# Depthwise-convolution matmul chunks gathered into the first step of the attention pipeline, with their Toeplitz loads, PSUM evictions and the convolution store moved to match

A Trainium2 kernel in raw Bass, reviewed for correctness before it was run.

## The reference

~~~python
import jax, jax.numpy as jnp
from jax import lax
import numpy as np
D_MODEL = 1024
BATCH = 1
SEQ = 2048
DEPTH = 1
DEC_BATCH = 8
DEC_SEQ = 1
PAST_LEN = 16384
PAGE_SIZE = 128
N_HEADS = 8
N_KV_HEADS = 2
HEAD_DIM = 64
Q_GROUP = N_HEADS // N_KV_HEADS
ATTN_DIM = N_HEADS * HEAD_DIM
KV_DIM = N_KV_HEADS * HEAD_DIM
WINDOW = 128
ATTN_BLOCK = WINDOW
ROPE_THETA = 10000.0
ATTN_SCALE = HEAD_DIM ** -0.5
CONV_CH = D_MODEL - ATTN_DIM
CONV_WIDTH = 31
MIX_DIM = ATTN_DIM + CONV_CH
IN_DIM = ATTN_DIM + 2 * KV_DIM + 2 * CONV_CH
N_GROUPS = 4
EXPERTS_PER_GROUP = 8
N_EXPERTS = N_GROUPS * EXPERTS_PER_GROUP
TOP_K_IN_GROUP = 2
D_FF_EXPERT = 256
DISPATCH_BLOCK = 128
LN_EPS = 1e-5
NEG_INF = -1e30
ALPHA = (2.0 * DEPTH) ** 0.25
BETA = (8.0 * DEPTH) ** -0.25
kernel_name = "hymba_swa_sink_conformer_hiermoe_step"
def layer_norm(x, g, b):
    xf = x.astype(jnp.float32)
    mu = jnp.mean(xf, axis=-1, keepdims=True)
    var = jnp.mean(jnp.square(xf - mu), axis=-1, keepdims=True)
    y = (xf - mu) * lax.rsqrt(var + LN_EPS) * g.astype(jnp.float32) + b.astype(jnp.float32)
    return y.astype(x.dtype)
def rope(x, pos):
    half = HEAD_DIM // 2
    inv = ROPE_THETA ** (-jnp.arange(half, dtype=jnp.float32) / half)
    ang = pos.astype(jnp.float32)[:, None] * inv
    cos = jnp.cos(ang)[:, None, :]
    sin = jnp.sin(ang)[:, None, :]
    x1 = x[..., :half].astype(jnp.float32)
    x2 = x[..., half:].astype(jnp.float32)
    return jnp.concatenate([x1 * cos - x2 * sin, x2 * cos + x1 * sin], axis=-1).astype(x.dtype)
def window_mask(qpos, kpos):
    d = qpos[..., :, None] - kpos[..., None, :]
    return (d >= 0) & (d < WINDOW) & (kpos[..., None, :] >= 0)
def attend(q, k, v, mask, sinks):
    s = jnp.einsum('...qkgd,...skd->...kgqs', q, k).astype(jnp.float32) * ATTN_SCALE
    s = jnp.where(mask, s, NEG_INF)
    sink = jnp.broadcast_to(sinks.astype(jnp.float32).reshape(N_KV_HEADS, Q_GROUP, 1, 1), s.shape[:-1] + (1,))
    p = jax.nn.softmax(jnp.concatenate([s, sink], axis=-1), axis=-1)[..., :-1]
    return jnp.einsum('...kgqs,...skd->...qkgd', p.astype(v.dtype), v)
def banded_window_attention(q, k, v, sinks):
    b, t = q.shape[0], q.shape[1]
    nblk = t // ATTN_BLOCK
    qb = q.reshape(b, nblk, ATTN_BLOCK, N_KV_HEADS, Q_GROUP, HEAD_DIM)
    def band(z):
        zp = jnp.pad(z, ((0, 0), (ATTN_BLOCK, 0), (0, 0), (0, 0)))
        zp = zp.reshape(b, nblk + 1, ATTN_BLOCK, N_KV_HEADS, HEAD_DIM)
        return jnp.concatenate([zp[:, :-1], zp[:, 1:]], axis=2)
    qpos = jnp.arange(t).reshape(nblk, ATTN_BLOCK)
    kp_all = jnp.arange(-ATTN_BLOCK, t).reshape(nblk + 1, ATTN_BLOCK)
    kpos = jnp.concatenate([kp_all[:-1], kp_all[1:]], axis=-1)
    mask = window_mask(qpos, kpos)
    out = attend(qb, band(k), band(v), mask[:, None, None], sinks)
    return out.reshape(b, t, ATTN_DIM)
def cached_window_attention(q, keys, vals, pos, sinks):
    b, t = q.shape[0], q.shape[1]
    kpos = pos[0] - WINDOW + jnp.arange(WINDOW + t)
    mask = window_mask(pos, kpos)
    out = attend(q, keys, vals, mask[None, None, None], sinks)
    return out.reshape(b, t, ATTN_DIM)
def depthwise_causal_conv(u_ext, w, bias):
    y = lax.conv_general_dilated(u_ext, w[:, None, :].astype(u_ext.dtype), window_strides=(1,),
                                 padding='VALID', dimension_numbers=('NWC', 'WIO', 'NWC'),
                                 feature_group_count=CONV_CH)
    return y + bias
def hier_moe(x2d, w_rg, w_re, w1, w3, w2):
    n = x2d.shape[0]
    lg = jnp.einsum('nd,dg->ng', x2d, w_rg).astype(jnp.float32)
    p_group = jax.nn.softmax(lg, axis=-1)
    g_idx = jnp.argmax(lg, axis=-1)
    p_g = jnp.take_along_axis(p_group, g_idx[:, None], axis=-1)[:, 0]
    le = jnp.einsum('nd,dge->nge', x2d, w_re).astype(jnp.float32)
    le_sel = jnp.take_along_axis(le, g_idx[:, None, None], axis=1)[:, 0]
    top_v, top_i = lax.top_k(le_sel, TOP_K_IN_GROUP)
    gate = p_g[:, None] * jax.nn.softmax(top_v, axis=-1)
    expert = g_idx[:, None] * EXPERTS_PER_GROUP + top_i
    nk = n * TOP_K_IN_GROUP
    e_flat = expert.reshape(-1)
    tok = jnp.arange(nk) // TOP_K_IN_GROUP
    counts = jnp.zeros((N_EXPERTS,), jnp.int32).at[e_flat].add(1)
    padded = (counts + DISPATCH_BLOCK - 1) // DISPATCH_BLOCK * DISPATCH_BLOCK
    pad_end = jnp.cumsum(padded)
    pad_start = pad_end - padded
    start = jnp.cumsum(counts) - counts
    order = jnp.argsort(e_flat, stable=True)
    e_sorted = e_flat[order]
    dest_sorted = pad_start[e_sorted] + (jnp.arange(nk) - start[e_sorted])
    dest = jnp.zeros((nk,), jnp.int32).at[order].set(dest_sorted.astype(jnp.int32))
    n_blocks = (nk + DISPATCH_BLOCK - 1) // DISPATCH_BLOCK + N_EXPERTS
    xbuf = jnp.zeros((n_blocks * DISPATCH_BLOCK, x2d.shape[1]), x2d.dtype).at[dest].set(x2d[tok])
    block_expert = jnp.clip(jnp.searchsorted(pad_end, jnp.arange(n_blocks) * DISPATCH_BLOCK, side='right'),
                            0, N_EXPERTS - 1)
    def run_block(args):
        xb, e = args
        h = jax.nn.silu(xb @ w1[e]) * (xb @ w3[e])
        return h @ w2[e]
    ybuf = lax.map(run_block, (xbuf.reshape(n_blocks, DISPATCH_BLOCK, -1), block_expert))
    y = ybuf.reshape(n_blocks * DISPATCH_BLOCK, -1)[dest].reshape(n, TOP_K_IN_GROUP, -1)
    return jnp.einsum('nk,nkd->nd', gate.astype(x2d.dtype), y)
def decoder_layer(x, pos, prev_k, prev_v, conv_prefix, w_in, b_in, sinks, conv_w, conv_b,
                  ln_conv_g, ln_conv_b, w_out, b_out, ln1_g, ln1_b, w_rg, w_re, w1, w3, w2,
                  ln2_g, ln2_b):
    nb, t, _ = x.shape
    proj = jnp.einsum('btd,de->bte', x, w_in) + b_in
    q, k, v, ca, cg = jnp.split(proj, [ATTN_DIM, ATTN_DIM + KV_DIM, ATTN_DIM + 2 * KV_DIM,
                                       ATTN_DIM + 2 * KV_DIM + CONV_CH], axis=-1)
    q = rope(q.reshape(nb, t, N_HEADS, HEAD_DIM), pos).reshape(nb, t, N_KV_HEADS, Q_GROUP, HEAD_DIM)
    k = rope(k.reshape(nb, t, N_KV_HEADS, HEAD_DIM), pos)
    v = v.reshape(nb, t, N_KV_HEADS, HEAD_DIM)
    if prev_k is None:
        attn = banded_window_attention(q, k, v, sinks)
        keys, vals = k, v
    else:
        keys = jnp.concatenate([prev_k, k], axis=1)
        vals = jnp.concatenate([prev_v, v], axis=1)
        attn = cached_window_attention(q, keys, vals, pos, sinks)
    new_k = keys[:, -WINDOW:]
    new_v = vals[:, -WINDOW:]
    u = ca * jax.nn.sigmoid(cg)
    u_ext = jnp.concatenate([conv_prefix, u], axis=1)
    conv = jax.nn.silu(layer_norm(depthwise_causal_conv(u_ext, conv_w, conv_b), ln_conv_g, ln_conv_b))
    new_conv = u_ext[:, -(CONV_WIDTH - 1):]
    mix = jnp.einsum('bte,ed->btd', jnp.concatenate([attn, conv], axis=-1), w_out) + b_out
    h = layer_norm(ALPHA * x + mix, ln1_g, ln1_b)
    f = hier_moe(h.reshape(nb * t, D_MODEL), w_rg, w_re, w1, w3, w2).reshape(nb, t, D_MODEL)
    y = layer_norm(ALPHA * h + f, ln2_g, ln2_b)
    return y, new_k, new_v, new_conv
def setup_inputs(seed: int = 0) -> dict:
    key = jax.random.key(seed)
    ks = jax.random.split(key, 24)
    def nrm(k, shape, scale):
        return jax.random.normal(k, shape, jnp.float32) * scale
    col_scale = jnp.ones((IN_DIM,), jnp.float32).at[ATTN_DIM + KV_DIM:ATTN_DIM + 2 * KV_DIM].set(BETA)
    return {
        "x_prompt": nrm(ks[0], (BATCH, SEQ, D_MODEL), 1.0),
        "x_sample": nrm(ks[1], (DEC_BATCH, DEC_SEQ, D_MODEL), 1.0),
        "cache_k": nrm(ks[2], (DEPTH, DEC_BATCH, WINDOW, N_KV_HEADS, HEAD_DIM), 1.0),
        "cache_v": nrm(ks[3], (DEPTH, DEC_BATCH, WINDOW, N_KV_HEADS, HEAD_DIM), 0.5),
        "state_conv": nrm(ks[4], (DEPTH, DEC_BATCH, CONV_WIDTH - 1, CONV_CH), 0.5),
        "w_in": nrm(ks[5], (DEPTH, D_MODEL, IN_DIM), D_MODEL ** -0.5) * col_scale,
        "b_in": nrm(ks[6], (DEPTH, IN_DIM), 0.02),
        "sinks": nrm(ks[7], (DEPTH, N_HEADS), 1.0),
        "conv_w": nrm(ks[8], (DEPTH, CONV_WIDTH, CONV_CH), CONV_WIDTH ** -0.5),
        "conv_b": nrm(ks[9], (DEPTH, CONV_CH), 0.02),
        "ln_conv_g": 1.0 + nrm(ks[10], (DEPTH, CONV_CH), 0.05),
        "ln_conv_b": nrm(ks[11], (DEPTH, CONV_CH), 0.02),
        "w_out": nrm(ks[12], (DEPTH, MIX_DIM, D_MODEL), MIX_DIM ** -0.5) * BETA,
        "b_out": nrm(ks[13], (DEPTH, D_MODEL), 0.02),
        "ln1_g": 1.0 + nrm(ks[14], (DEPTH, D_MODEL), 0.05),
        "ln1_b": nrm(ks[15], (DEPTH, D_MODEL), 0.02),
        "w_router_group": nrm(ks[16], (DEPTH, D_MODEL, N_GROUPS), D_MODEL ** -0.5),
        "w_router_expert": nrm(ks[17], (DEPTH, D_MODEL, N_GROUPS, EXPERTS_PER_GROUP), D_MODEL ** -0.5),
        "w1": nrm(ks[18], (DEPTH, N_EXPERTS, D_MODEL, D_FF_EXPERT), D_MODEL ** -0.5),
        "w3": nrm(ks[19], (DEPTH, N_EXPERTS, D_MODEL, D_FF_EXPERT), D_MODEL ** -0.5),
        "w2": nrm(ks[20], (DEPTH, N_EXPERTS, D_FF_EXPERT, D_MODEL), D_FF_EXPERT ** -0.5) * BETA,
        "ln2_g": 1.0 + nrm(ks[21], (DEPTH, D_MODEL), 0.05),
        "ln2_b": nrm(ks[22], (DEPTH, D_MODEL), 0.02),
    }
def reference(x_prompt, x_sample, cache_k, cache_v, state_conv, w_in, b_in, sinks, conv_w, conv_b,
              ln_conv_g, ln_conv_b, w_out, b_out, ln1_g, ln1_b, w_router_group, w_router_expert,
              w1, w3, w2, ln2_g, ln2_b):
    pos_p = jnp.arange(x_prompt.shape[1])
    pos_s = PAST_LEN + jnp.arange(x_sample.shape[1])
    zero_prefix = jnp.zeros((x_prompt.shape[0], CONV_WIDTH - 1, CONV_CH), x_prompt.dtype)
    yp, ys = x_prompt, x_sample
    kp_l, vp_l, cp_l, ks_l, vs_l, cs_l = [], [], [], [], [], []
    for l in range(DEPTH):
        params = (w_in[l], b_in[l], sinks[l], conv_w[l], conv_b[l], ln_conv_g[l], ln_conv_b[l],
                  w_out[l], b_out[l], ln1_g[l], ln1_b[l], w_router_group[l], w_router_expert[l],
                  w1[l], w3[l], w2[l], ln2_g[l], ln2_b[l])
        yp, kp, vp, cp = decoder_layer(yp, pos_p, None, None, zero_prefix, *params)
        ys, k_s, v_s, c_s = decoder_layer(ys, pos_s, cache_k[l], cache_v[l], state_conv[l], *params)
        kp_l.append(kp); vp_l.append(vp); cp_l.append(cp)
        ks_l.append(k_s); vs_l.append(v_s); cs_l.append(c_s)
    new_k_prompt = jnp.stack(kp_l)
    new_v_prompt = jnp.stack(vp_l)
    new_conv_prompt = jnp.stack(cp_l)
    new_k_sample = jnp.stack(ks_l)
    new_v_sample = jnp.stack(vs_l)
    new_conv_sample = jnp.stack(cs_l)
    return (yp, ys, new_k_prompt, new_v_prompt, new_conv_prompt, new_k_sample, new_v_sample, new_conv_sample)
_drawn_inputs = setup_inputs
def setup_inputs(seed=0):
    import zlib
    import numpy as np
    out = dict(_drawn_inputs(seed))
    spreads = {}
    factors = {'sinks': 59.807,
     'conv_b': 4.322,
     'ln_conv_g': 3.164,
     'ln_conv_b': 7.161,
     'ln2_b': 2.834,
     'b_out': 3.217}
    for name, (base, spread) in spreads.items():
        noise = np.random.default_rng([zlib.crc32(name.encode()), seed]).standard_normal(out[name].shape)
        drawn = base * np.exp(spread * noise) if base else spread * noise
        out[name] = __import__('jax').numpy.asarray(drawn.astype(out[name].dtype))
    for name, factor in factors.items():
        out[name] = (out[name] * factor).astype(out[name].dtype)
    return out
~~~

## The kernel before

This version passed the check below.

Parts that the change does not touch are left out, as marked.

~~~python
from contextlib import ExitStack
import numpy as np
import concourse.bass as bass
from concourse import mybir
F32 = mybir.dt.float32
I32 = mybir.dt.int32
U32 = mybir.dt.uint32
ALU = mybir.AluOpType
ACT = mybir.ActivationFunctionType
AX = mybir.AxisListType.X
P = 128
D = 1024
SEQ = 2048
DEC = 8
HEADS, KVH, HD = 8, 2, 64
G = HEADS // KVH
HALF = HD // 2
AD = HEADS * HD
KVD = KVH * HD
WIN = 128
CH = D - AD
TAPS = 31
IN = AD + 2 * KVD + 2 * CH
NG, EPG = 4, 8
NE = NG * EPG
FF = 256
EPS = 1e-5
ALPHA = 2.0 ** 0.25
SCALE = HD ** -0.5
NEG = -1e30
PAST = 16384
QKV = AD + 2 * KVD
KD = D // P
CC = CH // P
NT = SEQ // P
TOK = SEQ + DEC
PAIRS = 2 * TOK
NB = (PAIRS + NE * (P - 1)) // P
RING = 3
WR = 4
WCOLS = 2 * KD * FF + 2 * D
WINS = SEQ // 32
SPAN = 32 + TAPS - 1
CHUNKS = 16
MAXC = -(-TOK // P)
NBT = 64
assert NB <= NBT
UN = 6
CAP = MAXC * P
# ... lines 50 to 55 left out
NCONST = _n
# ... lines 57 to 83 left out
def laid_out(inputs):
# ... lines 85 to 102 left out
    got["cw"] = per_channel.reshape(TAPS + 3, CC, P).transpose(2, 1, 0).reshape(P, CC * (TAPS + 3))
    toe = np.zeros((CHUNKS, P, 8, 2, 2, 32), np.float32)
    channel = np.arange(CH).reshape(2, 2, CHUNKS, 8)
    for c in range(2):
        for i in range(32):
            toe[:, c * SPAN + i:c * SPAN + i + TAPS, :, :, c, i] = got["conv_w"][:, channel[c]].transpose(2, 0, 3, 1)
            toe[:, 2 * SPAN + c, :, :, c, i] = got["conv_b"][0][channel[c]].transpose(1, 2, 0)
    got["toe"] = toe.reshape(CHUNKS, P, 1024)
    wr = np.concatenate([got.pop("w_router_group"), got.pop("w_router_expert")], 1)
    got["wr"] = wr.reshape(P, KD * (NG + NE))
# ... lines 113 to 122 left out
SEMS = """const_in params_in wc_in0 wc_in1 wc_in2 wqkv_in w_out_in xt_in0 xt_in1 g_init ln1_in pad_in
pe_x c_ev sig_ok u_ok u_st ug_in toe_in0 toe_in1
pe_q q_ev kv_ev rope_q rope_k pe_T T_ev pe_scA pe_scB scA_ev scB_ev nmA_ok nmB_ok expA_ok expB_ok pA_ok pB_ok
pe_fA pe_fB ptA_ev ptB_ev pe_vB at_ev at_st pe_cv cv_ev cvd_st0 cvd_st1
cn_in0 cn_in1 am_in0 am_in1 xr_in0 xr_in1 bx_ok xb_ok cstat_ok cnm_ok z_ev pe_z zl_ok zs_ok mix_ok
pe_o0 pe_o1 o0_ev o1_ev lstat_ok lrs_ok dg_ok lz_ok h_ok h_out0 h_out1 pe_hT hT_ev pe_ro ro_ev ro_nm ro_e1 ro_d ro_e2
# ... lines 129 to 134 left out
def layer(nc, a, o, scratch):
    with ExitStack() as ctx:
        s = {n: ctx.enter_context(nc.semaphore(n)) for n in SEMS}
        def sb(name, cols, dt=F32, rows=P):
            return ctx.enter_context(nc.sbuf_tensor(name, [rows, cols], dt))
# ... lines 140 to 147 left out
        w_conv = view(big[:, 24576:32768], k=KD, n=2 * CH)
        conv_sb = view(big[:, 24576:32768], w=WINS, n=P)
        w_out = view(big[:, 0:8192], k=KD, n=D)
        wmem = big[:, 8192:32768]
# ... lines 152 to 154 left out
        C = {n: const[:, x:y] for n, (x, y) in _c.items()}
# ... lines 156 to 186 left out
        V = [take(KVD) for _ in range(3)]
# ... lines 188 to 215 left out
        NROW = DEC * (TAPS - 1) // 2
# ... lines 217 to 231 left out
        bank_T = ctx.enter_context(nc.psum_tensor("bank_T", [P, 1024], F32))
        bank_S = ctx.enter_context(nc.psum_tensor("bank_S", [P, 1024], F32))
        P0 = ctx.enter_context(nc.psum_tensor("P0", [P, 512], F32))
        P1 = ctx.enter_context(nc.psum_tensor("P1", [P, 512], F32))
        M0 = ctx.enter_context(nc.psum_tensor("M0", [P, 512], F32))
        M1 = ctx.enter_context(nc.psum_tensor("M1", [P, 512], F32))
        T8 = view(bank_T[:, :], k=KD, t=P)
        CA, CG = (P0, M0), (P1, M1)
        OUT = ((P0[:, :], P1[:, :]), (bank_S[:, 0:512], bank_S[:, 512:]))
        UP = [P0, P1, M1]
# ... lines 242 to 265 left out
        RSTD = ((0, 1), (1, 3), (3, 7), (7, 12), (12, NT + 1))
# ... lines 267 to 269 left out
        CONV_IN = list(range(NT + 1))
        QKV_IN = [NT] + list(range(NT))
        OUT_IN = [NT] + list(range(NT))
        LOADS = CONV_IN + QKV_IN
        STEPS = NT + 3
# ... lines 275 to 285 left out
        def _(sp):
# ... lines 287 to 290 left out
                    sp.dma_start(xT[load % 2][:, 0:KD * DEC], a["xt_sample"]).then_inc(s[f"xt_in{load % 2}"], 16)
                else:
                    sp.dma_start(xT[load % 2], a["xt_prompt"][tile]).then_inc(s[f"xt_in{load % 2}"], 16)
            def load_w_conv(piece, k0, k1):
                src = a["w_conv"].rearrange("p (k n) -> p k n", k=KD)[:, k0:k1, :]
                sp.dma_start(w_conv[:, k0:k1, :], src).then_inc(s[f"wc_in{piece}"], 16)
            def gather_windows(t):
                sp.wait_ge(s["u_st"], 16 * (t + 1))
                for c in range(2):
                    cols = slice(c * 256, (c + 1) * 256)
                    near = u_dram[P * t:P * (t + 1), cols].rearrange("(w j) p -> j w p", j=32)
                    far = u_dram[P * t + 32:P * (t + 1) + 32, cols].rearrange("(w j) p -> j w p", j=32)
                    sp.dma_start(ug[c * SPAN:c * SPAN + 32, 4 * t:4 * t + 4, :], near).then_inc(s["ug_in"], 16)
                    sp.dma_start(ug[c * SPAN + 32:(c + 1) * SPAN, 4 * t:4 * t + 4, :],
                                 far[0:SPAN - 32]).then_inc(s["ug_in"], 16)
            def load_toe(chunk):
                after(sp, s["pe_cv"], chunk - 2)
                sp.dma_start(big[:, 22528 + 1024 * (chunk % 2):22528 + 1024 * (chunk % 2 + 1)],
                             a["toe"][chunk]).then_inc(s[f"toe_in{chunk % 2}"], 16)
            load_xT(0)
            load_w_conv(0, 0, 2)
            load_w_conv(1, 2, 5)
            load_xT(1)
            load_w_conv(2, 5, KD)
            sp.dma_start(u_dram[0:TAPS - 1, :], a["zeros"][0:TAPS - 1, 0:CH]).then_inc(s["pad_in"], 16)
            sp.dma_start(w_qkv, a["w_qkv"].rearrange("p (k n) -> p k n", k=KD)).then_inc(s["wqkv_in"], 16)
            sp.dma_start(slots_dram, a["slots"]).then_inc(s["slots_in"], 16)
            for rows in (h_dram, acc_dram):
                sp.dma_start(rows[TOK:TOK + P, :], a["zeros"]).then_inc(s["dummy_out"], 16)
            sp.dma_start(u_dram[TAPS - 1 + SEQ:, :], a["zeros"][0:2, 0:CH]).then_inc(s["dummy_out"], 16)
            for src, dst in (("cache_k", "new_k_sample"), ("cache_v", "new_v_sample")):
                sp.dma_start(o[dst][:, 0:WIN - 1, :], a[src][:, 1:WIN, :]).then_inc(s["s_kc"], 16)
            sp.dma_start(o["new_conv_sample"][:, 0:TAPS - 2, :], a["state_conv"][:, 1:TAPS - 1, :]).then_inc(s["s_kc"], 16)
            for i, tile in enumerate(CONV_IN):
                load_xT(i + 2)
                if i == 1:
                    sp.wait_ge(s["g_init"], 1)
                    sp.wait_ge(s["pad_in"], 16)
                if i >= 1:
                    gather_windows(i - 1)
                after(sp, s["u_ok"], i)
                if tile < NT:
                    sp.dma_start(u_dram[TAPS - 1 + P * tile:TAPS - 1 + P * (tile + 1), :], u[i % 2]).then_inc(s["u_st"], 16)
                else:
                    sp.dma_start(o["new_conv_sample"][:, TAPS - 2, :], u[i % 2][0:DEC, :]).then_inc(s["s_row"], 16)
                if tile == NT - 1:
                    sp.dma_start(o["new_conv_prompt"], u[i % 2][P - TAPS + 1:P, :]).then_inc(s["last_out"], 16)
            sp.dma_start(Ks[0:WIN - 1], a["cache_k"][:, 1:WIN, :].rearrange("b s n -> s b n")).then_inc(s["s_cache"], 16)
            for i in range(2):
                src = a["state_conv"].rearrange("(i b) j n -> i (b j) n", i=2)[i]
                sp.dma_start(state_n[0:NROW, i], src).then_inc(s["s_state"], 16)
            load_toe(0)
            load_toe(1)
            for step in range(STEPS):
                t = step - 2
                if 0 <= t - 1:
                    after(sp, s["at_ev"], t - 1)
                    sp.dma_start(at_dram[t - 1], at_sb).then_inc(s["at_st"], 16)
                if step == 2:
                    sp.wait_ge(s["pe_sA"], 1)
                    sp.dma_start(Vs[0:WIN - 1], a["cache_v"][:, 1:WIN, :].rearrange("b s n -> s b n")).then_inc(s["s_vs"], 16)
                    sp.dma_start(Vs[WIN - 1:WIN], o["new_v_sample"][:, WIN - 1:WIN, :].rearrange("b s n -> s b n")
                                 ).then_inc(s["s_vs"], 16)
                if step == 1:
                    sp.wait_ge(s["kv_ev"], 1)
                    sp.dma_start(o["new_v_sample"][:, WIN - 1, :], v_s[0:DEC, :]).then_inc(s["s_row"], 16)
                    sp.wait_ge(s["rope_k"], 1)
                    sp.dma_start(o["new_k_sample"][:, WIN - 1, :], k_r[0:DEC, :]).then_inc(s["s_row"], 16)
                    sp.wait_ge(s["s_row"], 48)
                if step + 2 < NT + 1:
                    load_xT(NT + 1 + step + 2)
                if step + 2 < CHUNKS:
                    load_toe(step + 2)
                if step == NT + 2:
                    sp.wait_ge(s["pe_sB"], 1)
                    for i, name in enumerate(("ln1_g", "ln1_b", "b_out")):
                        sp.dma_start(lnx[:, D * i:D * (i + 1)], a[name].partition_broadcast(P)).then_inc(s["ln1_in"], 16)
                if step == CHUNKS:
                    sp.wait_ge(s["cv_ev"], CHUNKS)
                    dst = conv_dram.rearrange("(w i) (c h p) -> c h i w p", i=32, c=2, h=2)
                    for part, (lo, hi) in enumerate(((0, 16), (16, WINS))):
                        for h in range(2):
                            for c in range(2):
                                at = h * 64 + c * 32
                                sp.dma_start(dst[c, h][:, lo:hi, :], conv_sb[at:at + 32, lo:hi, :]).then_inc(s[f"cvd_st{part}"], 16)
                        if part == 0:
                            sp.wait_ge(s["pe_cv"], CHUNKS)
                            sp.dma_start(w_out, a["w_out"].rearrange("p (k n) -> p k n", k=KD)).then_inc(s["w_out_in"], 16)
                if step == NT + 1:
                    after(sp, s["rope_k"], NT)
                    sp.dma_start(o["new_k_prompt"], k_r).then_inc(s["last_out"], 16)
                    after(sp, s["kv_ev"], NT)
                    sp.dma_start(o["new_v_prompt"], V[(NT - 1) % 3]).then_inc(s["last_out"], 16)
            def load(e, q):
                at = q * WCOLS
                for m, name in enumerate(("w1", "w3", "w2")):
                    k = 2 if name == "w2" else KD
                    cols = D if name == "w2" else FF
                    if not isinstance(e, int):
                        sp.wait_ge(s["eids_ok"], 1)
                    if not isinstance(e, int) or e:
                        sp.wait_ge(s[f"w{m}_ld"], e * 16)
                    src = a[name][bass.ds(e, 1)].rearrange("e (p k) n -> (e p) (k n)", k=k)
                    sp.dma_start(wmem[:, at:at + k * cols], src).then_inc(s[f"w{m}_ld"], 16)
                    at += k * cols
            def load_conv(c):
                tile = OUT_IN[c]
                if tile == NT:
                    return
                after(sp, s["z_ev"], c - 2)
                sp.wait_ge(s["cvd_st0"], 64)
                if tile >= 4:
                    sp.wait_ge(s["cvd_st1"], 64)
                sp.dma_start(cn[c % 2], conv_dram[P * tile:P * (tile + 1), :]).then_inc(s[f"cn_in{c % 2}"], 16)
            def load_attn(c):
                tile = OUT_IN[c]
                if tile == NT:
                    return
                after(sp, s["pe_o1"], c - 2)
                sp.wait_ge(s["at_st"], 16 * NT)
                sp.dma_start(mixT[c % 2][:, 0:G, :].rearrange("p g t -> p (g t)"), at_dram[tile]).then_inc(s[f"am_in{c % 2}"], 16)
            def load_x(c):
                tile = OUT_IN[c]
                after(sp, s["o1_ev"], c - 2)
                src = a["x_sample"] if tile == NT else a["x_prompt"][P * tile:P * (tile + 1), :]
                sp.dma_start(xb[c % 2][0:rows_of(tile), :], src).then_inc(s[f"xr_in{c % 2}"], 16)
            def store_h(c):
                tile = OUT_IN[c]
                n = rows_of(tile)
                after(sp, s["h_ok"], c)
                sp.dma_start(h_dram[P * tile:P * tile + n, :], r[c % 2][0:n, :]).then_inc(s[f"h_out{c % 2}"], 16)
                sp.dma_start(acc_dram[P * tile:P * tile + n, :], r[c % 2][0:n, :]).then_inc(s[f"h_out{c % 2}"], 16)
            sp.wait_ge(s["last_out"], 48)
            after(sp, s["pe_T"], NT - 1)
            after(sp, s["pe_x"], 2 * NT + 1)
            for c in range(2):
                load_x(c)
                load_conv(c)
                load_attn(c)
            for c in range(NT + 1):
                if c + 2 <= NT:
                    load_conv(c + 2)
                if c >= 1:
                    store_h(c - 1)
                if c + 2 <= NT:
                    load_attn(c + 2)
                    load_x(c + 2)
                if c == 1:
                    load(0, 0)
# ... lines 440 to 470 left out
        def _(pe):
# ... lines 472 to 507 left out
            def values(t, half, pt):
# ... lines 509 to 515 left out
                return last
            def conv_part(chunk, part):
                if part == 0:
                    if chunk == 0:
                        pe.wait_ge(s["ug_in"], 16 * 4 * NT)
                        after(pe, s["c_ev"], NT)
                    pe.wait_ge(s[f"toe_in{chunk % 2}"], 16 * (chunk // 2 + 1))
                    after(pe, s["cv_ev"], chunk - 1)
                for slot in range(4 * part, 4 * part + 4):
                    for h in range(2):
                        channel = h * P + chunk * 8 + slot
                        last = mm(M1[h * 64:(h + 1) * 64, slot * 64:(slot + 1) * 64],
                                  toe[chunk % 2][0:2 * SPAN + 2, slot, h, :], ug[0:2 * SPAN + 2, :, channel],
                                  start=True, stop=True)
                if part == 1:
                    last.then_inc(s["pe_cv"], 1)
            def sample_piece(step):
                if step == 1:
                    pe.wait_ge(s["s_cache"], 16)
                    pe.wait_ge(s["s_state"], 32)
                    pe.wait_ge(s["rope_q"], 1)
                    pe.wait_ge(s["rope_k"], 1)
                    for b in range(DEC):
                        tr(T8[:, b, 0:WIN - 1], Ks[0:WIN - 1, b, :], ident[0:WIN - 1, 0:WIN - 1])
                    for g in range(G):
                        tr(M0[:, g * DEC:(g + 1) * DEC], q_r[0:DEC, g * P:(g + 1) * P], ident[0:DEC, 0:DEC])
                    for c in range(CC):
                        tr(M0[:, 64 + c * DEC:64 + (c + 1) * DEC], u[NT % 2][0:DEC, c * P:(c + 1) * P], ident[0:DEC, 0:DEC])
                    tr(M0[:, 96:96 + DEC], k_r[0:DEC, :], ident[0:DEC, 0:DEC])
                    for c in range(CC):
                        for i in range(2):
                            at = (c // 2) * 512 + (c % 2) * 2 * NROW + i * NROW
                            last = tr(bank_S[:, at:at + NROW], state_n[0:NROW, i, c * P:(c + 1) * P],
                                      ident[0:NROW, 0:NROW])
                    last.then_inc(s["pe_sA"], 1)
                elif step == 2:
                    pe.wait_ge(s["sA_ev"], 1)
                    for b in range(DEC):
                        for kv in range(KVH):
                            half = slice(kv * HD, (kv + 1) * HD)
                            dst = (M0[:, b * G:(b + 1) * G], bank_T[:, b * G:(b + 1) * G])[kv]
                            last = mm(dst, KsT[half, b, :], qTs[half, :, b], start=True, stop=True)
                    last.then_inc(s["pe_sB"], 1)
                elif step == 3:
                    pe.wait_ge(s["sA_ev"], 2)
                    tr(M0[0:64, 128:256], sT, ident).then_inc(s["pe_sC"], 1)
                elif step == 4:
                    pe.wait_ge(s["s_p"], 1)
                    tr(M0[:, 128:192], Ps, ident[0:64, 0:64]).then_inc(s["pe_sD"], 1)
                elif step == 5:
                    pe.wait_ge(s["sD_ev"], 1)
                    pe.wait_ge(s["s_vs"], 32)
                    for b in range(DEC):
                        last = mm(M0[:, 256 + b * HEADS:256 + (b + 1) * HEADS], Vs[:, b, :],
                                  PTs[:, b * HEADS:(b + 1) * HEADS], start=True, stop=True)
                    last.then_inc(s["pe_sF"], 1)
                elif step == 6:
                    pe.wait_ge(s["sconv_ok"], 1)
                    for c in range(CC):
                        last = tr(M0[0:DEC, c * P:(c + 1) * P], conv_s[:, c, :], ident)
                    last.then_inc(s["pe_sN"], 1)
            SAMPLE_DONE = {2: ("sA_ev", 2), 3: ("s_exp", 1), 4: ("sD_ev", 1), 5: ("s_fin", 1), 6: ("sN_ev", 1)}
            pe.wait_ge(s["const_in"], 16)
            pe.wait_ge(s["wqkv_in"], 16)
            after(pe, s["c_ev"], NT)
            for step in range(STEPS):
                t = step - 2
                I, S, VB = step <= NT, 0 <= t < NT, 0 <= t - 1 < NT
                load = NT + 1 + step
                if S:
                    if t == 0:
                        pe.wait_ge(s["sA_ev"], 1)
                    turn_qk(t)
                if step < CHUNKS:
                    conv_part(step, 0)
                if VB:
                    after(pe, s["ptB_ev"], t - 1)
                    values(t - 1, 1, ptB).then_inc(s["pe_vB"], 1)
                if S:
                    after(pe, s["T_ev"], t)
                    scores(0, s["pe_scA"])
                if I:
                    pe.wait_ge(s[f"xt_in{load % 2}"], 16 * (load // 2 + 1))
                    after(pe, s["q_ev"], step - 1)
                    project_in(P0, load, 0, AD, s["pe_q"])
                if 1 <= step <= 6:
                    if VB:
                        after(pe, s["at_ev"], t - 1)
                    sample_piece(step)
                if S:
                    after(pe, s["scA_ev"], t)
                    scores(1, s["pe_scB"])
                if I:
                    after(pe, s["kv_ev"], step - 1)
                    project_in(P1, load, AD, QKV, s["pe_x"])
                if S:
                    if step in SAMPLE_DONE:
                        name, count = SAMPLE_DONE[step]
                        pe.wait_ge(s[name], count)
                    after(pe, s["pA_ok"], t)
                    after(pe, s["ptB_ev"], t - 1)
                    flip(smA, s["pe_fA"])
                if step < CHUNKS:
                    conv_part(step, 1)
                if S:
                    after(pe, s["ptA_ev"], t)
                    after(pe, s["at_ev"], t - 1)
                    after(pe, s["kv_ev"], t + 1)
                    values(t, 0, ptA)
                    after(pe, s["pB_ok"], t)
                    flip(smB, s["pe_fB"])
            def turn_z(c):
                n = rows_of(OUT_IN[c])
                after(pe, s["z_ev"], c)
                after(pe, s["zl_ok"], c - 1)
                for q in range(CC):
                    last = tr(M1[:, q * P:q * P + n], z[c % 2][0:n, q * P:(q + 1) * P], ident[0:n, 0:n])
                last.then_inc(s["pe_z"], 1)
            def project_out(c, half, sem):
                n = rows_of(OUT_IN[c])
                lhs = mix_of(c)
                for k in range(KD):
                    if k == 0 and half == 0 and OUT_IN[c] < NT:
                        pe.wait_ge(s[f"am_in{c % 2}"], 16 * ((c - 1) // 2 + 1))
                    if k == G and half == 0:
                        after(pe, s["mix_ok"], c)
                    last = mm(OUT[c % 2][half][0:n, :], lhs[:, k, :], w_out[:, k, half * 512:(half + 1) * 512],
                              start=(k == 0), stop=(k == KD - 1))
                last.then_inc(s[sem], 1)
            def turn_h(c):
                n = rows_of(OUT_IN[c])
                after(pe, s["h_ok"], c)
                after(pe, s["hT_ev"], c - 1)
                for k in range(KD):
                    last = tr(T8[:, k, 0:n], r[c % 2][0:n, k::KD], ident[0:n, 0:n])
                last.then_inc(s["pe_hT"], 1)
            def router(c):
                n = rows_of(OUT_IN[c])
                after(pe, s["hT_ev"], c)
                after(pe, s["ro_ev"], c - 1)
                after(pe, s["rk_ev"], c - 1)
                for k in range(KD):
                    last = mm(M0[0:n, 0:NG + NE], hT[:, k, 0:n], wr_v[:, k, :], start=(k == 0), stop=(k == KD - 1))
                last.then_inc(s["pe_ro"], 1)
            def rank(c):
                n = rows_of(OUT_IN[c])
                after(pe, s["oh_ok"], c)
                after(pe, s["rk_ev"], c - 1)
                mm(M0[0:n, 64:64 + NE], C["before"][0:n, 0:n], ohs[0:n, :], start=True, stop=True)
                mm(M0[:, 64 + NE:64 + 2 * NE], C["ones"][0:n, :], ohs[0:n, :], start=True, stop=True).then_inc(s["pe_rk"], 1)
            after(pe, s["at_ev"], NT - 1)
            after(pe, s["cv_ev"], CHUNKS - 1)
            after(pe, s["q_ev"], NT)
            after(pe, s["kv_ev"], NT)
            turn_z(0)
            pe.wait_ge(s["w_out_in"], 16)
            for c in range(NT + 3):
                if c <= NT:
                    after(pe, s["o0_ev"], c - 2)
                    project_out(c, 0, "pe_o0")
                if c + 1 <= NT:
                    turn_z(c + 1)
                if 0 <= c - 2:
                    router(c - 2)
                if c <= NT:
                    after(pe, s["o1_ev"], c - 2)
                    project_out(c, 1, "pe_o1")
                if 0 <= c - 2:
                    rank(c - 2)
                if 0 <= c - 1 <= NT:
                    turn_h(c - 1)
            pe.wait_ge(s["tab_build"], 1)
            for q in range(3):
                last = mm(M0[0:1, q * NBT:(q + 1) * NBT], block_q[0:NBT, q:q + 1], ident[0:NBT, 0:NBT],
                          start=True, stop=True)
# ... lines 691 to 752 left out
        @block.scalar
        def _(act):
            fn = nc.scalar.activation
            for dst, src in ((b_in[:, :], a["b_in"].partition_broadcast(P)), (cw.rearrange("p c j -> p (c j)"), a["cw"]),
                             (nsink[:, :], a["sinks_set"].partition_broadcast(P)), (wr[:, :], a["wr"])):
                act.dma_start(dst, src).then_inc(s["params_in"], 16)
            for b in range(DEC):
                act.dma_start(s_ns[b * HEADS:(b + 1) * HEADS, :], a["sinks"].rearrange("a h -> h a")).then_inc(s["params_in"], 16)
            act.dma_start(const[:, :], a["consts"]).then_inc(s["const_in"], 16)
            for i, tile in enumerate(CONV_IN):
                n = rows_of(tile)
                after(act, s["c_ev"], i)
                fn(cgb[i % 2][0:n, :], cgb[i % 2][0:n, :], ACT.Sigmoid).then_inc(s["sig_ok"], 1)
            def exps(smx, c0, sem_in, sem_out, t):
                after(act, sem_in, t)
                for i in range(G):
                    fn(smx[:, i, :], smx[:, i, :], ACT.Exp, bias=nm[:, c0 + i:c0 + i + 1], scale=SCALE,
                       accum_out=rs[:, c0 + i:c0 + i + 1])
                fn(es[:, c0:c0 + G], dd[:, c0:c0 + G], ACT.Exp).then_inc(sem_out, 1)
            def sample_piece(step):
                if step == 1:
                    act.wait_ge(s["pe_sA"], 1)
                    for c in range(CC):
                        at = (c // 2) * 512 + (c % 2) * 2 * NROW
                        fn(ext[:, c, :, 0:TAPS - 1], bank_S[:, at:at + 2 * NROW].rearrange("p (b j) -> p b j", b=DEC), ACT.Copy)
                    fn(ext[:, :, :, TAPS - 1], view(M0[:, 64:96], c=CC, b=DEC), ACT.Copy)
                    fn(KsT[:, :, 0:WIN - 1], T8[:, :, 0:WIN - 1], ACT.Copy)
                    fn(KsT[:, :, WIN - 1], M0[:, 96:96 + DEC], ACT.Copy)
                    fn(qTs.rearrange("p g b -> p (g b)"), M0[:, 0:32], ACT.Copy).then_inc(s["sA_ev"], 1)
                elif step == 2:
                    act.wait_ge(s["pe_sB"], 1)
                    sT4 = view(sT, b=DEC, kv=KVH, g=G)
                    for kv, bank in enumerate((M0[:, 0:DEC * G], bank_T[:, 0:DEC * G])):
                        last = fn(sT4[:, :, kv, :], view(bank, b=DEC, g=G), ACT.Copy)
                    last.then_inc(s["sA_ev"], 1)
                elif step == 3:
                    act.wait_ge(s["sm_ok"], 1)
                    fn(Ps, M0[0:64, 128:256], ACT.Exp, bias=s_nm, scale=SCALE, accum_out=s_rs)
                    fn(s_es, s_dd, ACT.Exp).then_inc(s["s_exp"], 1)
                elif step == 4:
                    act.wait_ge(s["pe_sD"], 1)
                    fn(PTs, M0[:, 128:192], ACT.Copy).then_inc(s["sD_ev"], 1)
                elif step == 5:
                    act.wait_ge(s["pe_sF"], 1)
                    o_v = M0[:, 256:256 + 64].rearrange("p (b kv g) -> p kv g b", b=DEC, kv=KVH)
                    fn(mix_sT[0:HD, 0:G], o_v[0:HD, 0], ACT.Copy)
                    fn(mix_sT[HD:P, 0:G], o_v[HD:P, 1], ACT.Copy).then_inc(s["s_fin"], 1)
                elif step == 6:
                    act.wait_ge(s["pe_sN"], 1)
                    fn(cn[0][0:DEC, :], M0[0:DEC, :], ACT.Copy).then_inc(s["sN_ev"], 1)
            for step in range(STEPS):
                t = step - 2
                S, VB = 0 <= t < NT, 0 <= t - 1 < NT
                if S:
                    after(act, s["pe_T"], t)
                    if t == 0:
                        act.wait_ge(s["g_init"], 1)
                    fn(qT.rearrange("p g t -> p (g t)"), bank_S[:, 0:AD], ACT.Copy)
                    fn(kT2[:, (t % 2) * P:(t % 2 + 1) * P], bank_S[:, AD:AD + P], ACT.Copy).then_inc(s["T_ev"], 1)
                if VB:
                    after(act, s["pe_vB"], t - 1)
                    after(act, s["at_st"], t - 2, per=16)
                    fn(at_sb, M0[:, :], ACT.Copy).then_inc(s["at_ev"], 1)
                if S:
                    exps(smA, 0, s["nmA_ok"], s["expA_ok"], t)
                if 1 <= step <= 6:
                    sample_piece(step)
                if S:
                    exps(smB, G, s["nmB_ok"], s["expB_ok"], t)
                    after(act, s["pe_fA"], t)
                    fn(ptA.rearrange("p i w t -> p (i w t)"), bank_T[:, :], ACT.Copy).then_inc(s["ptA_ev"], 1)
                if step < CHUNKS:
                    after(act, s["pe_cv"], step)
                    fn(conv_sb[:, :, step * 8:step * 8 + 8], M1[:, :].rearrange("p (j w) -> p w j", j=8),
                       ACT.Copy).then_inc(s["cv_ev"], 1)
                if S:
                    after(act, s["pe_fB"], t)
                    fn(ptB.rearrange("p i w t -> p (i w t)"), bank_T[:, :], ACT.Copy).then_inc(s["ptB_ev"], 1)
            def normal_conv(c):
                n = rows_of(OUT_IN[c])
                after(act, s["cnm_ok"], c)
                after(act, s["pe_z"], c - 2)
                fn(z[c % 2][0:n, :], cn[c % 2][0:n, :], ACT.Identity, bias=cnm[c % 2][0:n, :],
                   scale=crs[c % 2][0:n, :]).then_inc(s["z_ev"], 1)
            def swish_conv(c):
                n = rows_of(OUT_IN[c])
                after(act, s["zl_ok"], c)
                fn(zsig[:, :, 0:n], zlin[:, :, 0:n], ACT.Sigmoid).then_inc(s["zs_ok"], 1)
            def scale_h(c):
                n = rows_of(OUT_IN[c])
                after(act, s["dg_ok"], c)
                after(act, s["lrs_ok"], c)
                fn(r[c % 2][0:n, :], r[c % 2][0:n, :], ACT.Copy, scale=lrs[0:n, :]).then_inc(s["lz_ok"], 1)
            def gate_exps(c):
                n = rows_of(OUT_IN[c])
                after(act, s["ro_nm"], c)
                fn(eg4[0:n, :], lg8[0:n, 0:NG], ACT.Exp, bias=ngm[0:n, :], scale=1.0, accum_out=gsum[0:n, :]).then_inc(s["ro_e1"], 1)
                after(act, s["ro_d"], c)
                fn(re2[0:n, :], rd[0:n, :], ACT.Exp).then_inc(s["ro_e2"], 1)
            def turned_h(c):
                n = rows_of(OUT_IN[c])
                after(act, s["pe_hT"], c)
                after(act, s["pe_ro"], c - 1)
                fn(hT[:, :, 0:n], T8[:, :, 0:n], ACT.Copy).then_inc(s["hT_ev"], 1)
            normal_conv(0)
            normal_conv(1)
            swish_conv(0)
            for c in range(NT + 3):
                if 0 <= c - 1 <= NT:
                    scale_h(c - 1)
                if c + 2 <= NT:
                    normal_conv(c + 2)
                if c + 1 <= NT:
                    swish_conv(c + 1)
                if 0 <= c - 2:
                    gate_exps(c - 2)
                if 0 <= c - 1 <= NT:
                    turned_h(c - 1)
            act.wait_ge(s["eids_ok"], 1)
            act.wait_ge(s["sc_out0"], 32 * (NT // 2 + 1))
            act.wait_ge(s["sc_out1"], 32 * (NT // 2))
            n_blocks = act.value_load(nblk_i[0:1, :], min_val=PAIRS // P + 1, max_val=NB)
            def slots(b, j6):
                at = act.value_load(block_i[0:1, bass.ds(b + 2 * NBT, 1)], min_val=0, max_val=NE * CAP - P)
                act.dma_start(tab[:, j6], slots_dram[bass.ds(at, P), :]).then_inc(s[f"tab_in{j6 % RING}"], 16)
            def turned(b):
                after(act, s["pe_xg"], b)
                after(act, s["pe_up"], b - 1)
                fn(xgT.rearrange("p k t -> p (k t)"), bank_T[:, :], ACT.Copy).then_inc(s["xgT_ev"], 1)
            def gated(b, j):
                after(act, s["pe_up"], b)
                after(act, s["g_ok"], b - 1)
                fn(sg, UP[j][:, 0:FF], ACT.Sigmoid).then_inc(s["a_sig"], 1)
            def result(b, j, j6):
                after(act, s["pe_dn"], b + 1)
                after(act, s["y_out"], b - RING, per=16)
                fn(ye[:, j * D:j * D + 512], bank_S[:, 0:512], ACT.Copy, scale=tab[:, j6, 1:2]).then_inc(s["y_ev0"], 1)
            for b in range(RING):
                slots(b, b)
            turned(0)
            for b in range(UN):
                gated(b, b % RING)
                turned(b + 1)
                if b:
                    result(b - 1, (b - 1) % RING, b - 1)
                slots(b + RING, (b + RING) % UN)
# ... lines 899 to 909 left out
            for t in range(NT + 1):
# ... lines 911 to 913 left out
                zz = out_t[0:n, t]
                fn(zz, zz, ACT.Copy, scale=c_rs[0:n, t:t + 1]).then_inc(s["c_z"], 1)
        @block.vector
        def _(v):
# ... lines 918 to 996 left out
            for step in range(STEPS):
                t = step - 2
                I, S = step <= NT, 0 <= t < NT
# ... lines 1000 to 1043 left out
            def gain_conv(c):
                n = rows_of(OUT_IN[c])
                after(v, s["pe_z"], c)
                for q in range(CC):
                    last = ts(zlin[:, q, 0:n], M1[:, q * P:q * P + n], cw[:, q, TAPS + 1:TAPS + 2],
                              cw[:, q, TAPS + 2:TAPS + 3], ALU.mult, ALU.add)
                last.then_inc(s["zl_ok"], 1)
# ... lines 1051 to 1342 left out
INS = {
# ... lines 1344 to 1349 left out
OUTS = {
# ... lines 1351 to 1357 left out
def kernel(**inputs):
# ... lines 1359 to 1362 left out
    for name, value in arrays.items():
        a[name[3:]] = nc.dram_tensor(name, value.shape, F32, kind="ExternalInput").ap()
    o = {name: nc.dram_tensor(f"out_{name}", flat, F32, kind="ExternalOutput").ap()
         for name, (flat, _) in OUTS.items()}
    h_dram = nc.dram_tensor("h_rows", (TOK + P, D), F32, kind="Internal").ap()
    acc_dram = nc.dram_tensor("sum_rows", (TOK + P, D), F32, kind="Internal").ap()
    slots_dram = nc.dram_tensor("slot_rows", (NE * CAP, 2), F32, kind="Internal").ap()
    u_dram = nc.dram_tensor("u_rows", (SEQ + 32, CH), F32, kind="Internal").ap()
    conv_dram = nc.dram_tensor("conv_rows", (SEQ, CH), F32, kind="Internal").ap()
    at_dram = nc.dram_tensor("attn_cols", (NT, P, AD), F32, kind="Internal").ap()
# ... lines 1373 to 1376 left out
~~~

## The change

The sixteen Toeplitz matmul chunks of the causal convolution were spread over the first sixteen attention steps, one per step in two halves. This version issues them back to back at step 0: the sync queue streams chunks 2 to 15 through the two Toeplitz buffers, the tensor engine runs both halves of each chunk, and the scalar engine copies each finished bank into `conv_sb`. With the convolution finished early, its DRAM store and the `w_out` load move from step 16 to step 3. The later attention steps are left free of convolution work.

~~~diff
--- before.py
+++ after.py
@@ -358,15 +358,16 @@
                     sp.dma_start(o["new_k_sample"][:, WIN - 1, :], k_r[0:DEC, :]).then_inc(s["s_row"], 16)
                     sp.wait_ge(s["s_row"], 48)
                 if step + 2 < NT + 1:
                     load_xT(NT + 1 + step + 2)
-                if step + 2 < CHUNKS:
-                    load_toe(step + 2)
+                if step == 0:
+                    for chunk in range(2, CHUNKS):
+                        load_toe(chunk)
                 if step == NT + 2:
                     sp.wait_ge(s["pe_sB"], 1)
                     for i, name in enumerate(("ln1_g", "ln1_b", "b_out")):
                         sp.dma_start(lnx[:, D * i:D * (i + 1)], a[name].partition_broadcast(P)).then_inc(s["ln1_in"], 16)
-                if step == CHUNKS:
+                if step == 3:
                     sp.wait_ge(s["cv_ev"], CHUNKS)
                     dst = conv_dram.rearrange("(w i) (c h p) -> c h i w p", i=32, c=2, h=2)
                     for part, (lo, hi) in enumerate(((0, 16), (16, WINS))):
                         for h in range(2):
@@ -585,10 +586,12 @@
                 if S:
                     if t == 0:
                         pe.wait_ge(s["sA_ev"], 1)
                     turn_qk(t)
-                if step < CHUNKS:
-                    conv_part(step, 0)
+                if step == 0:
+                    for chunk in range(CHUNKS):
+                        conv_part(chunk, 0)
+                        conv_part(chunk, 1)
                 if VB:
                     after(pe, s["ptB_ev"], t - 1)
                     values(t - 1, 1, ptB).then_inc(s["pe_vB"], 1)
                 if S:
@@ -614,10 +617,8 @@
                         pe.wait_ge(s[name], count)
                     after(pe, s["pA_ok"], t)
                     after(pe, s["ptB_ev"], t - 1)
                     flip(smA, s["pe_fA"])
-                if step < CHUNKS:
-                    conv_part(step, 1)
                 if S:
                     after(pe, s["ptA_ev"], t)
                     after(pe, s["at_ev"], t - 1)
                     after(pe, s["kv_ev"], t + 1)
@@ -820,12 +821,13 @@
                 if S:
                     exps(smB, G, s["nmB_ok"], s["expB_ok"], t)
                     after(act, s["pe_fA"], t)
                     fn(ptA.rearrange("p i w t -> p (i w t)"), bank_T[:, :], ACT.Copy).then_inc(s["ptA_ev"], 1)
-                if step < CHUNKS:
-                    after(act, s["pe_cv"], step)
-                    fn(conv_sb[:, :, step * 8:step * 8 + 8], M1[:, :].rearrange("p (j w) -> p w j", j=8),
-                       ACT.Copy).then_inc(s["cv_ev"], 1)
+                if step == 0:
+                    for chunk in range(CHUNKS):
+                        after(act, s["pe_cv"], chunk)
+                        fn(conv_sb[:, :, chunk * 8:chunk * 8 + 8], M1[:, :].rearrange("p (j w) -> p w j", j=8),
+                           ACT.Copy).then_inc(s["cv_ev"], 1)
                 if S:
                     after(act, s["pe_fB"], t)
                     fn(ptB.rearrange("p i w t -> p (i w t)"), bank_T[:, :], ACT.Copy).then_inc(s["ptB_ev"], 1)
             def normal_conv(c):
~~~

## The check

The check is the build for the chip, then a run in the instruction-level simulator with its race detector on. The run must end, and the outputs must be finite and agree with the reference within bounds. The ways it can end:

A. it passes
B. a data race: two accesses to the same memory (SBUF, PSUM or DRAM) that nothing orders, a PSUM bank conflict among them
C. a semaphore race: a wait that different increments can meet, or an increment or clear that is not ordered with a wait and can change what the wait sees
D. deadlock or hang: instructions wait on each other for ever, whether the build finds the cycle, the simulator stops, or the run times out
E. NaN or inf turns up in an output or on the way
F. wrong values: finite, but they differ from the reference by more than the check allows
G. a read of memory that was never written or still holds another tile's data, or an access out of bounds
H. the build refuses the kernel: no space, an operand or instruction that the hardware rules do not allow, or a check of the builder such as low-precision accumulation
I. the chip stops the program with an error

## The review, before the run

The main risk is the order of three in-order queues (SP, PE, ACT) inside step 0, because fourteen chunk loads and sixteen chunk computations now sit in one trip.

**Semaphore order at step 0 (least trusted).**
- SP reaches step 0 with toe chunks 0 and 1 and xT loads 0 to 18 issued. The preceding loop runs `load_xT(i + 2)` for i = 0..16.
- Its next instruction is `load_xT(NT + 1 + step + 2)`, which is load 19. Only after that comes `for chunk in range(2, CHUNKS): load_toe(chunk)`.
- Load 19 goes to `xT[1]`. That buffer still holds load 17, the sample tile that PE projects at step 0 (`load = NT + 1 + step` = 17).
- The head of `load_xT` is not shown, but a two-buffer `xT` needs a wait for load 17 to be consumed. The version before passed the race detector, so the wait must exist.
- `pe_x` counts one per load: the later `after(sp, s["pe_x"], 2 * NT + 1)` means 34 = 17 + 17. The wait is therefore most likely `pe_x` >= 18.

On PE, the eighteenth increment comes from `project_in(P1, load, AD, QKV, s["pe_x"])` at step 0. That call now stands behind the whole new loop of `conv_part(chunk, 0)` and `conv_part(chunk, 1)`. Tracing the loop:
- Chunk 0: `toe_in0` >= 16 is met, and `pe_cv` becomes 1. ACT evicts, and `cv_ev` becomes 1.
- Chunk 1: `toe_in1` >= 16 and `cv_ev` >= 1 are met. `pe_cv` and then `cv_ev` become 2.
- Chunk 2: `pe.wait_ge(s[f"toe_in{chunk % 2}"], 16 * (chunk // 2 + 1))` asks for `toe_in0` >= 32. Only `load_toe(2)` supplies that, and SP has not reached it.

The cycle is SP at load 19 waiting for `pe_x` = 18 while it stands at 17, and PE at chunk 2 waiting for `toe_in0` = 32 while it stands at 16. ACT waits for `pe_cv` = 3. No other queue issues toe loads or raises `pe_x`.

If the hidden wait used `pe_q` instead, the result would be the same, since `project_in(P0, ...)` also follows the loop. In the old order, `conv_part(0, 0)` needed only the preloaded chunk 0, and both projections ran before chunk 2 was wanted. Issuing the toe loads before load 19 would break the cycle.

**Other places checked.**
- Toe buffers: `after(sp, s["pe_cv"], chunk - 2)` holds each reload until its predecessor is consumed. The two semaphores alternate, so no two loads in flight share one.
- Bank M1: each chunk waits `after(pe, s["cv_ev"], chunk - 1)`, and ACT waits `pe_cv` for that chunk. The earlier use as a gate bank is closed by `after(pe, s["c_ev"], NT)`.
- `conv_sb` over `w_conv`: the first write follows `pe_cv` = 1, which follows all convolution projections.
- `ug`: sixteen gathers of four DMAs give 1024, which equals the wait `16 * 4 * NT`.
- ACT at step 0 has no earlier wait, since S, VB and the sample piece are all off. It does reach its eviction loop.
- Store at step 3: it waits `cv_ev` >= 16. The `w_out` load into `big[:, 0:8192]` waits `pe_cv` >= 16, so all convolution reads would be complete.
- Totals over the loops stay 16 for `pe_cv`, 16 for `cv_ev` and 8 × 16 on each toe semaphore.
- Shapes, dtypes, slices and arithmetic of each chunk are unchanged. Nothing new is allocated, so a build refusal is unlikely.

Everything that runs before the stall is ordered as before or by the waits above, so no race or bad read should come first.

A 2%, B 1%, C 1%, D 94%, E 0%, F 1%, G 0%, H 1%, I 0%.

Forecast: D.

## The result

The version deadlocked.

~~~text
DeadlockException: Deadlock detected!
simulate(): machine quiescent with 19 timeline(s) still parked — deadlock:
  core 0 I-1118: parked on SemWait { wait: SyncWait { sync_type: semaphore, id: 118, ant_name: Some("toe_in0"), wait_mode: sem_ge_imm, wait_value: Some(32), wait_reg: None }, receive_overhead_ns: 12 }
  core 0 I-223: parked on SemWait { wait: SyncWait { sync_type: semaphore, id: 112, ant_name: Some("pe_x"), wait_mode: sem_ge_imm, wait_value: Some(18), wait_reg: None }, receive_overhead_ns: 0 }
  core 0 I-4413: parked on SemWait { wait: SyncWait { sync_type: semaphore, id: 144, ant_name: Some("pe_cv"), wait_mode: sem_ge_imm, wait_value: Some(3), wait_reg: None }, receive_overhead_ns: 8 }
  core 0 I-4415: parked on DeviceAcquire { device: Engine { engine: Activation, component: WAIT_STAGE }, role: OTHER, parts: DeviceParts { mask: 65535, mode: 0 } }
  core 0 I-4417: parked on DeviceAcquire { device: Engine { engine: Activation, component: WAIT_STAGE }, role: OTHER, parts: DeviceParts { mask: 65535, mode: 0 } }
  core 0 I-4419: parked on DeviceAcquire { device: Engine { engine: Activation, component: WAIT_STAGE }, role: OTHER, parts: DeviceParts { mask: 65535, mode: 0 } }
  core 0 I-4421: parked on DeviceAcquire { device: Engine { engine: Activation, component: WAIT_STAGE }, role: OTHER, parts: DeviceParts { mask: 65535, mode: 0 } }
  core 0 I-4423: parked on DeviceAcquire { device: Engine { engine: Activation, component: WAIT_STAGE }, role: OTHER, parts: DeviceParts { mask: 65535, mode: 0 } }
  core 0 I-4425: parked on DeviceAcquire { device: Engine { engine: Activation, component: WAIT_STAGE }, role: OTHER, parts: DeviceParts { mask: 65535, mode: 0 } }
  core 0 I-4427: parked on DeviceAcquire { device: Engine { engine: Activation, component: WAIT_STAGE }, role: OTHER, parts: DeviceParts { mask: 65535, mode: 0 } }
  core 0 I-4429: parked on DeviceAcquire { device: Engine { engine: Activation, component: WAIT_STAGE }, role: OTHER, parts: DeviceParts { mask: 65535, mode: 0 } }
  core 0 I-4437: parked on DeviceAcquire { device: Engine { engine: Activation, component: ISSUE_QUEUE }, role: OTHER, parts: DeviceParts { mask: 65535, mode: 0 } }
  core 0 I-5750: parked on SemWait { wait: SyncWait { sync_type: semaphore, id: 120, ant_name: Some("pe_q"), wait_mode: sem_ge_imm, wait_value: Some(1), wait_reg: None }, receive_overhead_ns: 7 }
  core 0 I-5751: parked on DeviceAcquire { device: Engine { engine: DVE, component: WAIT_STAGE }, role: OTHER, parts: DevicePart
~~~

## The repair

A later version passed the same check. Against the failing version:

~~~diff
--- before.py
+++ after.py
@@ -333,41 +333,38 @@
                     sp.dma_start(u_dram[TAPS - 1 + P * tile:TAPS - 1 + P * (tile + 1), :], u[i % 2]).then_inc(s["u_st"], 16)
                 else:
                     sp.dma_start(o["new_conv_sample"][:, TAPS - 2, :], u[i % 2][0:DEC, :]).then_inc(s["s_row"], 16)
                 if tile == NT - 1:
                     sp.dma_start(o["new_conv_prompt"], u[i % 2][P - TAPS + 1:P, :]).then_inc(s["last_out"], 16)
             sp.dma_start(Ks[0:WIN - 1], a["cache_k"][:, 1:WIN, :].rearrange("b s n -> s b n")).then_inc(s["s_cache"], 16)
             for i in range(2):
                 src = a["state_conv"].rearrange("(i b) j n -> i (b j) n", i=2)[i]
                 sp.dma_start(state_n[0:NROW, i], src).then_inc(s["s_state"], 16)
-            load_toe(0)
-            load_toe(1)
+            for chunk in range(CHUNKS):
+                load_toe(chunk)
             for step in range(STEPS):
                 t = step - 2
                 if 0 <= t - 1:
                     after(sp, s["at_ev"], t - 1)
                     sp.dma_start(at_dram[t - 1], at_sb).then_inc(s["at_st"], 16)
                 if step == 2:
                     sp.wait_ge(s["pe_sA"], 1)
                     sp.dma_start(Vs[0:WIN - 1], a["cache_v"][:, 1:WIN, :].rearrange("b s n -> s b n")).then_inc(s["s_vs"], 16)
                     sp.dma_start(Vs[WIN - 1:WIN], o["new_v_sample"][:, WIN - 1:WIN, :].rearrange("b s n -> s b n")
                                  ).then_inc(s["s_vs"], 16)
                 if step == 1:
                     sp.wait_ge(s["kv_ev"], 1)
                     sp.dma_start(o["new_v_sample"][:, WIN - 1, :], v_s[0:DEC, :]).then_inc(s["s_row"], 16)
                     sp.wait_ge(s["rope_k"], 1)
                     sp.dma_start(o["new_k_sample"][:, WIN - 1, :], k_r[0:DEC, :]).then_inc(s["s_row"], 16)
                     sp.wait_ge(s["s_row"], 48)
                 if step + 2 < NT + 1:
                     load_xT(NT + 1 + step + 2)
-                if step == 0:
-                    for chunk in range(2, CHUNKS):
-                        load_toe(chunk)
                 if step == NT + 2:
                     sp.wait_ge(s["pe_sB"], 1)
                     for i, name in enumerate(("ln1_g", "ln1_b", "b_out")):
                         sp.dma_start(lnx[:, D * i:D * (i + 1)], a[name].partition_broadcast(P)).then_inc(s["ln1_in"], 16)
                 if step == 3:
                     sp.wait_ge(s["cv_ev"], CHUNKS)
                     dst = conv_dram.rearrange("(w i) (c h p) -> c h i w p", i=32, c=2, h=2)
                     for part, (lo, hi) in enumerate(((0, 16), (16, WINS))):
                         for h in range(2):
~~~

## Which parts matter

Each of these was run through the same check:

- only the part of the repair at lines 342 to 343 (from `load_toe(0)`) of the failing version: failed with a data race ("RaceCondition: Single-core race (core 0) / WRITE(big) without proper synchronization with prior op WRITE(big) that updates toe_in0 to 144, but this WRITE only waited on toe_in0 >= 128. Both are SDMA packets (numbered per (queue, engine) ring, over the whole run, in the order their producers registered them): prior is packets on HWDGE queue of SP (qSPDynamicHW) engines 0,1,2,3,4,5,6,7,8,9,10,11,12,13,14,15 (#133 on engine 0); current is packets on HWDGE queue of SP (qSPDynamicHW) engines 0,1,2,3,4,5,6,7,8,9,10,11,12,13,14,15 (#135 on engine 0): same ring ")
- only the part of the repair at lines 362 to 364 (from `if step == 0:`) of the failing version: deadlocked, as before

## Why

The fault is the order of work inside step 0 on two in-order queues, SP and PE. The change put all sixteen chunks into one PE trip, while SP still issued an unrelated load ahead of the Toeplitz loads those chunks need.

**SP in code order at step 0.**
- Before the step loop it has issued `load_toe(0)`, `load_toe(1)` and xT loads 0 to 18. The last come from `load_xT(i + 2)` with i up to 16.
- In the step loop it first meets `load_xT(NT + 1 + step + 2)`, which is load 19.
- Only after that comes `for chunk in range(2, CHUNKS): load_toe(chunk)`.

**PE in code order at step 0.**
- First comes the loop of `conv_part(chunk, 0)` and `conv_part(chunk, 1)` over sixteen chunks.
- Then come `project_in(P0, ..., s["pe_q"])` and `project_in(P1, ..., s["pe_x"])`, which consume load 17.

Chunks 0 and 1 run from the preloaded buffers. Chunk 2 waits for `16 * (chunk // 2 + 1)` = 32 on `toe_in0`, and one even load has given 16. This is the parked wait on `toe_in0` with value 32. The load that would raise it, `load_toe(2)`, stands behind load 19 on SP.

SP at load 19 is parked on `pe_x` with value 18. Load 19 reuses `xT[1]` from load 17, which is the eighteenth load because the numbers start at 0. The increment for load 17 is on the `project_in(P1, ...)` that stands behind chunk 2 on PE. So SP waits for a later PE instruction and PE waits for a later SP instruction.

The other named waits are victims:
- The scalar engine waits for `pe_cv` = 3, which is chunk 2's eviction. The other Activation lines are instructions parked behind it for the wait stage or the issue queue.
- The wait on `pe_q` = 1, with a DVE instruction parked next to it, is for step 0's `project_in(P0, ...)`, which also follows the convolution loop.

**The repair.** The hunk that replaces `load_toe(0)` and `load_toe(1)` with a loop over all `CHUNKS` before the step loop breaks the cycle. In that loop SP waits only on `pe_cv`, up to 14 for chunk 15. PE reaches those values without load 19, because step 0 needs only load 17. Load 19 is issued after the toe loads, and its `pe_x` wait is met once PE finishes the chunks and the projection. This orders the work differently and hides nothing.

The other hunk removes the `if step == 0:` loop. Alone it deadlocked as before. Chunks 2 to 15 then have no load at all, so PE's wait for 32 on `toe_in0` can never be met.

The first hunk alone ended in a data race, because chunks 2 to 15 are loaded a second time. After eight even loads `toe_in0` is 128. The ninth, chunk 2 again, raises it to 144. The tenth, chunk 4 again, writes the same half of the buffer. Its only guard is `after(sp, s["pe_cv"], chunk - 2)`, long since met, so nothing orders it after the ninth. The message's 144 against 128 fits this count. SP's knowledge of 128 fits load 19's wait, which follows PE's chunk 14.

So the first hunk removes the deadlock, and the second removes the duplicates that the first would leave. Both are needed. The store at step 3 was kept by the repair and has nothing to do with the fault.

Moving the step-0 toe loop above the `load_xT` line of that step should break the same cycle.

**Not settled.** The head of `load_xT`, the body of `after` and the `pe_x` increments of the convolution projections are left out above. The value of `pe_x` at the stop is not printed; 17 is inferred from one increment per load. The list of parked timelines is cut off.

## On a chip

Yes: the kernel would hang there too, since the two waits need each other's later instructions and nothing else shown raises either semaphore. This rests on the code and on the Trainium skill, "Debugging Trainium Hangs", which gives an unsatisfiable set of semaphore waits as a cause of hangs; it was not run on a chip.

## The review in hindsight

The review was right, and the tool's waits match it: `toe_in0` 32, `pe_x` 18 and `pe_cv` 3.

The deciding step was to read SP's step 0 line by line and see that "Its next instruction is `load_xT(NT + 1 + step + 2)`, which is load 19", ahead of the toe loop. It then asked what load 19's buffer still held and which PE instruction frees it. The wait itself was not visible. The review recovered it from the two-buffer reuse of `xT` and from the count 34 in `after(sp, s["pe_x"], 2 * NT + 1)`, and it checked that waiting on `pe_q` instead would not change the outcome.

It also stated the cure, toe loads before load 19, which is what the repair does. The places it closed (toe buffer reuse, M1, `conv_sb`, the store at step 3) produced no complaint in the repaired version.

## What to carry to other kernels

When work spread over pipeline steps is gathered into one step, list each queue's instructions of that step in code order and find, for every wait, the increment that meets it and what stands ahead of that increment on its own queue. A buffer-reuse wait for an unrelated stream can sit ahead of the loads the gathered work needs. When loads are moved to an earlier place, remove the old ones in the same edit: here keeping both gave a race, and removing without adding deadlocked.
